# A change to a kernel

A Trainium2 kernel in Tile. Each change is traced through the code before it is run; then its result is given, and at the end why.

## The inputs

From the reference program:

~~~python
D_MODEL = 1024
BATCH = 1
SEQ = 1024
DEPTH = 1
N_META = 16
GDN_HEADS = D_MODEL // 256
GDN_DK = 128
GDN_DV = 128
FOX_HEADS = D_MODEL // 128
FOX_DH = 64
D_MIX = GDN_HEADS * GDN_DV + FOX_HEADS * FOX_DH
CONV_K = 4
CHUNK = 64
BLOCK_Q = 128
D_FF = -(-8 * D_MODEL // (3 * 256)) * 256
EPS = 1e-6
MASK_VALUE = -1e30
GDN_QKV = 2 * GDN_HEADS * GDN_DK + GDN_HEADS * GDN_DV
IN_SIZES = (GDN_HEADS * GDN_DK, GDN_HEADS * GDN_DK, GDN_HEADS * GDN_DV, GDN_HEADS * GDN_DV,
            GDN_HEADS, GDN_HEADS,
            FOX_HEADS * FOX_DH, FOX_HEADS * FOX_DH, FOX_HEADS * FOX_DH, FOX_HEADS)
D_IN = sum(IN_SIZES)
IN_SPLITS = tuple(int(s) for s in np.cumsum(IN_SIZES)[:-1])
kernel_name = "hymba_gdn_fox_hybrid_layer"
_drawn_inputs = setup_inputs
def setup_inputs(seed: int = 0) -> dict:
    key = jax.random.key(seed)
    ks = jax.random.split(key, 15)
    nrm = jax.random.normal
    dt = jnp.exp(jax.random.uniform(ks[6], (DEPTH, GDN_HEADS), minval=math.log(1e-3), maxval=math.log(1e-1)))
    return {
        "x": nrm(ks[0], (BATCH, SEQ, D_MODEL), jnp.float32),
        "meta_tokens": nrm(ks[1], (N_META, D_MODEL), jnp.float32),
        "attn_norm_w": 1.0 + 0.02 * nrm(ks[2], (DEPTH, D_MODEL), jnp.float32),
        "w_in": nrm(ks[3], (DEPTH, D_MODEL, D_IN), jnp.float32) * D_MODEL ** -0.5,
        "conv_w": nrm(ks[4], (DEPTH, CONV_K, GDN_QKV), jnp.float32) * CONV_K ** -0.5,
        "a_log": jnp.log(jax.random.uniform(ks[5], (DEPTH, GDN_HEADS), minval=1.0, maxval=16.0)),
        "dt_bias": dt + jnp.log(-jnp.expm1(-dt)),
        "gdn_norm_w": 1.0 + 0.02 * nrm(ks[7], (DEPTH, GDN_DV), jnp.float32),
        "fgate_b": 2.0 + 0.5 * nrm(ks[8], (DEPTH, FOX_HEADS), jnp.float32),
        "w_out": nrm(ks[9], (DEPTH, D_MIX, D_MODEL), jnp.float32) * D_MIX ** -0.5,
        "ffn_norm_w": 1.0 + 0.02 * nrm(ks[10], (DEPTH, D_MODEL), jnp.float32),
        "w_gate": nrm(ks[11], (DEPTH, D_MODEL, D_FF), jnp.float32) * D_MODEL ** -0.5,
        "w_up": nrm(ks[12], (DEPTH, D_MODEL, D_FF), jnp.float32) * D_MODEL ** -0.5,
        "w_down": nrm(ks[13], (DEPTH, D_FF, D_MODEL), jnp.float32) * D_FF ** -0.5,
        "final_norm_w": 1.0 + 0.02 * nrm(ks[14], (D_MODEL,), jnp.float32),
    }
def setup_inputs(seed=0):
    import zlib
    import numpy as np
    out = dict(_drawn_inputs(seed))
    spreads = {}
    factors = {'attn_norm_w': 3.374, 'gdn_norm_w': 6.799, 'ffn_norm_w': 11.542, 'final_norm_w': 8.258}
    for name, (base, spread) in spreads.items():
        noise = np.random.default_rng([zlib.crc32(name.encode()), seed]).standard_normal(out[name].shape)
        drawn = base * np.exp(spread * noise) if base else spread * noise
        out[name] = __import__('jax').numpy.asarray(drawn.astype(out[name].dtype))
    for name, factor in factors.items():
        out[name] = (out[name] * factor).astype(out[name].dtype)
    return out
~~~

## The kernel

This version passes the check below. Parts that the changes do not touch are left out, as marked.

~~~python
import math
from contextlib import ExitStack, nullcontext
import concourse.bass as bass
import concourse.tile as tile
from concourse import mybir
from concourse._compat import with_exitstack
from concourse.masks import make_identity
F32 = mybir.dt.float32
F32R = mybir.dt.float32r
AF = mybir.ActivationFunctionType
ALU = mybir.AluOpType
AX = mybir.AxisListType
P = 128
D = 1024
KT = D // P
NM = 16
S = 1024
T = NM + S
NT = S // P
GH = 4
FH = 8
DH = 64
DFF = 2816
NFF = DFF // P
EPS = 1e-6
WMAX = 1056
GQ, GK, GV, GZ, FQ, FK, FV = 0, 512, 1024, 1536, 2056, 2568, 3080
TCH = ((0, 348), (348, 346), (694, 346))
GRP = 4
LV0 = (76.0, 119.0)
LAT = 0.4
ATT0 = 9.0
# ... lines 33 to 39 stand in the diff
        self.t = 0.0
        self.eng = {"act": 0.0, "dve": 0.0, "pool": 0.0}
        self.chains = []
        self.fill = None
        self.fill_at = 0.0
    def pe(self, us):
        self.t += us
        return self.t
    def on(self, eng, us, ready=None):
        self.eng[eng] = max(self.eng[eng], self.t) + us
        return max(self.eng[eng], (self.t if ready is None else ready) + us) + LAT
    def add(self, gen, ready=0.0, front=False):
        self.chains.insert(0 if front else len(self.chains), [gen, ready])
    def step_fill(self):
        r = "end" if self.fill is None else next(self.fill, "end")
        if r == "end":
            self.fill = None
        self.fill_at = r if isinstance(r, float) else 0.0
        return self.fill is not None
    def run(self, until):
        while not until():
            due = [c for c in self.chains if c[1] <= self.t]
            if not due and self.fill_at <= self.t and self.step_fill():
# ... lines 63 to 78 left out
def tile_hymba_layer(ctx, tc, x, meta, attn_norm_w, w_in, conv_w, a_log, dt_bias, gdn_norm_w,
                     fgate_b, w_out, ffn_norm_w, w_gate, w_up, w_down, final_norm_w, out):
# ... lines 81 to 84 left out
    const = ctx.enter_context(tc.tile_pool(name="const", bufs=1))
    dram = ctx.enter_context(tc.tile_pool(name="dram", bufs=1, space=bass.MemoryType.DRAM))
    ps = ctx.enter_context(tc.tile_pool(name="ps", bufs=1, space=bass.MemoryType.PSUM))
# ... lines 88 to 104 left out
    for _ in range(WARM):
        nc.tensor.matmul(warm[:, :P], ones, ones, start=True, stop=True)
    triu = const.tile([P, P], F32, name="triu")
    nc.gpsimd.memset(triu, 1.0)
    nc.gpsimd.affine_select(triu, triu, pattern=[[1, P]], compare_op=ALU.is_ge, fill=0.0,
                            base=0, channel_multiplier=-1)
    mhalf = const.tile([P, 32], F32, name="mhalf")
    nc.gpsimd.memset(mhalf, -0.5)
    rinv = const.tile([P, FH, NT], F32, name="rinv")
    gc_d = dram.tile([GH, S], F32, name="gc_d")
    rk_d = dram.tile([GH, T], F32, name="rk_d")
    rec_d = dram.tile([NT, P, 8, GH, P], F32, name="rec_d")
    ad_d = dram.tile([2, 4, 2, NT, 32, 32], F32, name="ad_d")
    ud_d = dram.tile([2, 4, 32, 2, NT, 32], F32, name="ud_d")
    am_d = dram.tile([GH, NM, NM], F32, name="am_d")
    um_d = dram.tile([GH, NM, NM], F32, name="um_d")
    q_d = dram.tile([4, 2, P, S], F32, name="q_d")
    k_d = dram.tile([4, P, 2, T], F32, name="k_d")
    v_d = dram.tile([FH, T, P], F32, name="v_d")
# ... lines 124 to 131 stand in the diff
        return cast
    def load_w(parts, name):
        n = sum(m for _, m in parts)
        raw = wraw.tile([P, WMAX], F32, tag="raw", name=f"raw_{name}")
        o = 0
        for src, m in parts:
            d = raw[:, o:o + m]
            if len(src.shape) == 3:
                d = d.rearrange("p (k c) -> p k c", k=src.shape[1])
            nc.sync.dma_start(d, src)
            o += m
        hi = wsp.tile([P, WMAX], F32R, tag="whi", name=f"whi_{name}")
        lo = wsp.tile([P, WMAX], F32R, tag="wlo", name=f"wlo_{name}")
        split(hi[:, :n], lo[:, :n], raw[:, :n])
        return hi, lo
    def win_block(c0, n, name):
        ws = ([], [])
        for i in range(2):
            k0 = KT // 2 * i
            hl = load_w([(w_in_v[:, k0:k0 + KT // 2, c0:c0 + n], KT // 2 * n)], f"{name}_{i}")
            for o, t in zip(ws, hl):
# ... lines 153 to 160 left out
    od = PeOrder()
# ... lines 162 to 168 left out
    def inv_rms(dst, ssq, n, scale, tmp):
        nc.vector.tensor_scalar(tmp, ssq, scale, EPS, op0=ALU.mult, op1=ALU.add)
        nc.gpsimd.tensor_tensor(dst, tmp, mhalf[:tmp.shape[0], :n], op=ALU.pow)
    def bcast(ap, shape):
        return ap.to_broadcast(shape) if hasattr(ap, "to_broadcast") else ap.broadcast_to(shape)
    uctx = ExitStack()
    upool = uctx.enter_context(tc.tile_pool(name="upool", bufs=1, side="right"))
    uh = upool.tile([P, KT, T], F32R, name="uh")
    ul = upool.tile([P, KT, T], F32R, name="ul")
    gplc = ExitStack()
    gpool = gplc.enter_context(tc.tile_pool(name="gpool", bufs=1))
    pre = ExitStack()
    xp = pre.enter_context(tc.tile_pool(name="xp", bufs=3))
    xc = pre.enter_context(tc.tile_pool(name="xc", bufs=1))
    nwb = xc.tile([P, D], F32, name="nwb")
    x0 = xp.tile([P, D], F32, tag="xt", name="xt_0")
    nc.sync.dma_start(x0, x[0:P])
    nc.sync.dma_start(nwb, attn_norm_w[0].partition_broadcast(P))
    def norm_to(src, rows, wb, hi, lo, col, pool, nm):
        junk = pool.tile([P, D], F32, tag="junk", name=f"jk_{nm}")
        st = pool.tile([P, 4], F32, tag="st", name=f"st_{nm}")
        nc.scalar.activation(junk[:rows], src[:rows], AF.Square, accum_out=st[:rows, 0:1])
        inv_rms(st[:rows, 2:3], st[:rows, 0:1], 1, 1.0 / D, st[:rows, 1:2])
        xn = pool.tile([P, D], F32, tag="xn", name=f"xn_{nm}")
        nc.vector.scalar_tensor_tensor(xn[:rows], src[:rows], st[:rows, 2:3], wb[:rows],
                                       op0=ALU.mult, op1=ALU.mult)
        for g in range(2):
            pt = ps_t(f"pt_{nm}_{g}")
            pv = pt.rearrange("p (a b) -> p a b", a=4)[:, :, :rows]
            for i in range(4):
                k = 4 * g + i
                nc.tensor.transpose(pv[:, i, :], xn[:rows, P * k:P * k + P], ident[:rows, :rows])
            split_dst = (hi[:, 4 * g:4 * g + 4, col:col + rows], lo[:, 4 * g:4 * g + 4, col:col + rows])
            split(split_dst[0], split_dst[1], pv)
# ... lines 203 to 216 left out
    fr = gpool.tile([P, NT + 1, FH], F32, name="fr")
    nc.gpsimd.memset(gt[:, NT], 0.0)
    nc.gpsimd.memset(fr[:, NT], 0.0)
    zp = pre.enter_context(tc.tile_pool(name="zp", bufs=2))
    def load_norm(t):
        rows = NM if t < 0 else P
        if t:
            xt = xp.tile([P, D], F32, tag="xt", name=f"xt_{t}")
# ... lines 225 to 229 left out
    def gate_out(t, acc, pool, tag, h0):
        zt = pool.tile([P, 4, 2, DH], F32, tag=tag, name=f"zt{h0}_{t}")
        zt = zt.rearrange("p a b c -> p (a b c)")[:, :256].rearrange("p (h c) -> p h c", h=2)
        nc.scalar.activation(zt, acc[:, :256].rearrange("p (h c) -> p h c", h=2), AF.Silu)
        nc.gpsimd.tensor_tensor(zt, zt, gnw[:, None, :].broadcast_to([P, 2, P]), op=ALU.mult)
        nc.sync.dma_start(rec_d[t, :, 7, h0:h0 + 2], zt)
    w = None
    for t in range(NT):
        load_norm(t)
        if w is None:
            w = win_block(GZ + 256, 264, "z1")
            nc.sync.dma_start(gnw, gdn_norm_w[0].partition_broadcast(P))
# ... lines 242 to 247 left out
    pre.close()
    def softplus(y, n, nm):
        a = gpool.tile([P, (NT + 1) * FH], F32, tag="spa", name=f"spa_{nm}")[:, :(NT + 1) * n].rearrange("p (t h) -> p t h", h=n)
        b = gpool.tile([P, (NT + 1) * FH], F32, tag="spb", name=f"spb_{nm}")[:, :(NT + 1) * n].rearrange("p (t h) -> p t h", h=n)
        u = gpool.tile([P, (NT + 1) * FH], F32, tag="spu", name=f"spu_{nm}")[:, :(NT + 1) * n].rearrange("p (t h) -> p t h", h=n)
        l = gpool.tile([P, (NT + 1) * FH], F32, tag="spl", name=f"spl_{nm}")[:, :(NT + 1) * n].rearrange("p (t h) -> p t h", h=n)
        V = nc.vector
        V.scalar_tensor_tensor(a, y, -1.0, y, op0=ALU.mult, op1=ALU.min)
        nc.scalar.activation(a, a, AF.Exp)
        V.tensor_scalar(u, a, 1.0, None, op0=ALU.add)
        nc.scalar.activation(l, u, AF.Ln)
        V.scalar_tensor_tensor(b, u, -1.0, a, op0=ALU.add, op1=ALU.subtract)
# ... lines 260 to 262 left out
        V.tensor_scalar(a, y, 0.0, None, op0=ALU.max)
# ... lines 264 to 267 left out
    nc.sync.dma_start(gsm[:, 0:4], a_log[0].partition_broadcast(P))
    nc.sync.dma_start(gsm[:, 4:8], dt_bias[0].partition_broadcast(P))
    nc.sync.dma_start(gsm[:, 8:16], fgate_b[0].partition_broadcast(P))
# ... lines 271 to 278 left out
    nc.vector.tensor_scalar(beta, beta, 1.0, None, op0=ALU.add)
# ... lines 280 to 282 left out
    nc.vector.tensor_add(ya, gt[:, :, 4:8], gsm[:, None, 4:8].broadcast_to([P, NS, GH]))
    gl = softplus(ya, GH, "g")
    nc.vector.tensor_mul(gl, gl, nea[:, None, :].broadcast_to([P, NS, GH]))
# ... lines 286 to 318 left out
    nc.sync.dma_start(gcmr, gcm_d.partition_broadcast(NM))
    fp = uctx.enter_context(tc.tile_pool(name="fp", bufs=2, side="right"))
    fvc = ExitStack()
    fvp = fvc.enter_context(tc.tile_pool(name="fvp", bufs=3, side="right"))
    gpc = ExitStack()
    ip = gpc.enter_context(tc.tile_pool(name="ip", bufs=1, side="right"))
    gp = gpc.enter_context(tc.tile_pool(name="gp", bufs=1))
# ... lines 326 to 336 left out
    def conv_silu(w, m0, m, dst, nm):
        xt = gp.tile([P, 3 + T], F32, tag="cx", bufs=2, name=f"cx_{nm}")
        nc.gpsimd.memset(xt[:, 0:3], 0.0)
        for c0, n in TCH:
            acc = proj_fm(w, m0, c0, n, f"pj_{nm}_{c0}")
            nc.scalar.copy(xt[:, 3 + c0:3 + c0 + n], acc[:, :n])
        y = gp.tile([P, T], F32, tag="cy", name=f"cy_{nm}")
        nc.vector.tensor_scalar(y, xt[:, 0:T], cw[:, 0, m:m + 1], None, op0=ALU.mult)
        for i in range(1, 4):
            nc.vector.scalar_tensor_tensor(y, xt[:, i:i + T], cw[:, i, m:m + 1], y,
                                           op0=ALU.mult, op1=ALU.add)
        nc.scalar.activation(dst, y, AF.Silu)
    def tr8(src, nm):
        pts = []
        for g in range(2):
            pt = ps_t(f"tr_{nm}_{g}")
            for i in range(4):
                c = NM + P * (4 * g + i)
                nc.tensor.transpose(pt[:, P * i:P * i + P], src[:, c:c + P], ident)
# ... lines 356 to 359 left out
    def gdn_pre(h, kq, vt):
# ... lines 361 to 363 left out
        sq = gp.tile([P, S], F32, tag="sq", name=f"sq_{h}")
        for g, pt in enumerate(tr8(kq[:, 0], f"k{h}")):
            nc.scalar.copy(ktok[:, 4 * g:4 * g + 4], v3(pt, 4))
        nc.scalar.activation(sq, ktok.rearrange("p t c -> p (t c)"), AF.Square)
        nc.vector.tensor_reduce(stat[:, 0:NT], v3(sq), AX.X, ALU.add)
# ... lines 369 to 373 left out
        sq = gp.tile([P, S], F32, tag="sq", name=f"sqm_{h}")
        nc.scalar.activation(sq[:NM, :P], mkv[:, 0], AF.Square, accum_out=stat[:NM, NT:NT + 1])
        sq = gp.tile([P, S], F32, tag="sq", name=f"sqq_{h}")
        for g, pt in enumerate(tr8(kq[:, 1], f"q{h}")):
            nc.scalar.activation(sq[:, 512 * g:512 * g + 512], pt, AF.Square)
        nc.vector.tensor_reduce(stat[:, NS:NS + NT], v3(sq), AX.X, ALU.add)
        nc.vector.tensor_scalar(stat, stat, EPS, None, op0=ALU.add)
# ... lines 381 to 391 left out
        nc.sync.dma_start(rkr, rk_d[h].partition_broadcast(P))
        nc.vector.tensor_mul(kq[:, 0], kq[:, 0], rkr)
        gcr = gp.tile([P, NT, P], F32, tag="gcr", name=f"gcr_{h}")
        nc.sync.dma_start(gcr, gc_d[h].partition_broadcast(P).rearrange("p (t c) -> p t c", c=P))
        e = gp.tile([P, NT, P], F32, tag="e", name=f"e_{h}")
        nc.vector.tensor_sub(e, gcr, gcs[:, 0:NT, h:h + 1].broadcast_to([P, NT, P]))
# ... lines 398 to 422 left out
        nc.gpsimd.tensor_tensor(ktok, ktok, kf[:, :, None].broadcast_to([P, NT, P]), op=ALU.mult)
        vtok = gp.tile([P, NT, P], F32, tag="sq", name=f"vtok_{h}")
# ... lines 425 to 446 left out
    V = nc.vector
    def invert(a, u, pr, n, rows):
        for i in range(1, n):
            m = rows(i)
            V.tensor_tensor(pr[:, 0:m, 0:i + 1], u[:, 0:m, 0:i + 1],
                            a[:, i:i + 1, 0:i + 1].broadcast_to([u.shape[0], m, i + 1]), op=ALU.mult)
            V.tensor_reduce(u[:, 0:m, i], pr[:, 0:m, 0:i + 1], AX.X, ALU.add)
# ... lines 454 to 499 left out
    gpc.close()
    akc = ExitStack()
    ak = akc.enter_context(tc.tile_pool(name="ak", bufs=1))
    lvc = ExitStack()
    lp = lvc.enter_context(tc.tile_pool(name="lp", bufs=1))
    def b3(col):
        return col[:, :, None].broadcast_to([col.shape[0], col.shape[1], P])
    def levels(hp):
# ... lines 508 to 516 left out
        for b in range(4):
            r = slice(32 * b, 32 * b + 32)
# ... lines 519 to 521 left out
        rq_ = [(slice(32 * b, 32 * b + 32), slice(32 * b + 32, 32 * b + 64), b) for b in (0, 2)]
        v4 = lambda ap: ap.rearrange("p (h t c) -> p h t c", h=2, t=NT)
        yield LV0[hp]
        py = v4(ps_s(f"py_{hp}"))
# ... lines 526 to 535 left out
        py = v4(ps_s(f"pu_{hp}"))
# ... lines 537 to 546 left out
        lo, hi = slice(0, 64), slice(64, 128)
        t2s = {}
        def up2(i, t0):
            h = 2 * hp + i
            p2 = ps_s(f"py2_{h}_{t0}").rearrange("p (a t c) -> p a t c", a=2, t=4)
            for t in range(4):
                nc.tensor.transpose(p2[lo, 0, t], u[lo, i, t0 + t, lo], ident[lo, lo])
            for t in range(4):
                nc.tensor.matmul(p2[lo, 1, t], na[hi, i, t0 + t, lo], u[hi, i, t0 + t, hi],
# ... lines 556 to 558 left out
            nc.scalar.copy(t2, p2[lo])
            t2s[i, t0] = t2, od.on("act", 0.5)
        def up3(i, t0):
            h, ts = 2 * hp + i, slice(t0, t0 + 4)
            t2, _ = t2s[i, t0]
            p3 = ps_t(f"py3_{h}_{t0}").rearrange("p (a t c) -> p a t c", a=2, t=4)
            for t in range(4):
                nc.tensor.matmul(p3[lo, 0, t], t2[:, 0, t], t2[:, 1, t], start=True, stop=True,
                                 tile_position=(0, 0))
            od.pe(0.45)
            V.tensor_copy(u[lo, i, ts, hi], p3[lo, 0])
            od.on("dve", 0.35)
            ub = lp.tile([P, 4, P], F32, tag="ub", bufs=2, name=f"ub_{h}_{t0}")
            nc.gpsimd.tensor_tensor(ub, u[:, i, ts], b3(beta[:, ts, h]), op=ALU.mult)
            nc.sync.dma_start(rec_d[ts, :, 3, h].rearrange("t p c -> p t c"), ub)
# ... lines 574 to 583 left out
    scc = ExitStack()
# ... lines 585 to 598 left out
    def fox_proj(dst, chunks, off, scale, nm):
        for b in range(2):
            w = fox_w.pop(0)
            for i in range(2):
                m = 2 * b + i
                for ci, (c0, n) in enumerate(chunks):
                    if (i, ci) == (0, 1):
                        fox_load()
                    acc = ps_mm(f"pj_{nm}{m}_{c0}")
# ... lines 608 to 612 left out
                    hl = fp.tile([P, 2, 348], F32R, tag="fhl", name=f"fhl_{nm}{m}_{c0}")
                    nc.scalar.activation(hl[:, 0, :n], acc[:, :n], AF.Copy, scale=scale)
                    nc.vector.scalar_tensor_tensor(hl[:, 1, :n], acc[:, :n], scale, hl[:, 0, :n].bitcast(F32),
                                                   op0=ALU.mult, op1=ALU.subtract)
                    last[0] = nc.sync.dma_start(dst(m)[:, :, c0 - off:c0 - off + n], hl[:, :, :n].bitcast(F32))
# ... lines 618 to 621 left out
    def meta_state():
        mkv = sp.tile([P, 2, GH, P], F32, tag="ra", bufs=2, name="mkv")[:NM]
        nc.sync.dma_start(mkv, mkv_d.rearrange("h s a c -> s a h c"))
        yield od.t + 5.0
        ub = ak.tile([NM, GH, NM], F32, name="ubm")
        V.tensor_mul(ub, umt, beta[:NM, NT, :, None].broadcast_to([NM, GH, NM]))
        pv = ps_s("pvm")
        for h in range(GH):
            nc.tensor.matmul(pv[:NM, P * h:P * h + P], ub[:, h], mkv[:, 1, h], start=True, stop=True)
# ... lines 631 to 642 left out
    def chunk(t):
        h3 = lambda ap: ap.rearrange("p (h c) -> p h c", h=GH)
        ra = sp.tile([P, 2, GH, P], F32, tag="ra", bufs=2, name=f"ra_{t}")
        nc.sync.dma_start(ra, rec_d[t, :, 1:3])
# ... lines 647 to 652 left out
        kt, vtk, ub, ktd, qt, qkd = ra[:, 0], ra[:, 1], rb[:, 0], rb[:, 1], rc[:, 0], rc[:, 1]
        s = st["s"]
        p1 = ps_s(f"p1_{t}")
        for h in range(GH):
            nc.tensor.matmul(p1[:, P * h:P * h + P], kt[:, h], s[:, h], start=True, stop=True)
        od.pe(0.87)
        r = sp.tile([P, GH, P], F32, tag="r", bufs=1, name=f"r_{t}")
        for h in range(GH):
            V.scalar_tensor_tensor(r[:, h], p1[:, P * h:P * h + P], negc_[:, t, h:h + 1], vtk[:, h],
                                   op0=ALU.mult, op1=ALU.add)
        yield od.on("dve", 1.1)
        p2n = ps_s(f"pvn_{t}")
        for h in range(GH):
            nc.tensor.matmul(p2n[:, P * h:P * h + P], ub[:, h], r[:, h], start=True, stop=True)
# ... lines 667 to 688 left out
        od.add(chunk_out(t, oc, zt), od.on("act", 0.5))
        yield rdy
    def chunk_out(t, oc, zt):
        h3 = lambda ap: ap.rearrange("p (h c) -> p h c", h=GH)
        sq = cp.tile([P, GH, P], F32, tag="osq", bufs=2, name=f"osq_{t}")
        nc.scalar.activation(sq, oc, AF.Square)
        os = cp.tile([P, 3, GH], F32, tag="os", bufs=2, name=f"os_{t}")
        V.tensor_reduce(os[:, 0], sq, AX.X, ALU.add)
# ... lines 697 to 708 left out
        cols = slice(P * t, P * t + P)
        split(ogh[:, :, cols], ogl[:, :, cols], h3(pt))
        outs_left.discard(t)
    ccol = gpool.tile([P, FH, NT], F32, name="ccol")
    def csum():
        yf = gpool.tile([P, NS, FH], F32, name="yf")
        nc.vector.scalar_tensor_tensor(yf, fr, -1.0, gsm[:, None, 8:16].broadcast_to([P, NS, FH]),
                                       op0=ALU.mult, op1=ALU.subtract)
        lf = softplus(yf, FH, "f")
        cs = gpool.tile([P, NS, FH], F32, name="cs")
# ... lines 719 to 724 left out
        car = gpool.tile([P, NT + 1, FH], F32, name="car")
# ... lines 726 to 728 left out
        nc.vector.tensor_add(cs[:, 0:NT], car[:, 0:NT], pc[:, 0:64].rearrange("p (t h) -> p t h", h=FH))
# ... lines 730 to 736 left out
        nc.tensor.transpose(pc2[:FH, P:P + NM], cs[:NM, NT, :], ident[:NM, :NM])
        crow = gpool.tile([64, P + NM], F32, tag="rows", name="crow")
        nc.vector.tensor_copy(crow[:, :P], pc2[:64, :P])
        nc.vector.tensor_copy(crow[:FH, P:], pc2[:FH, P:P + NM])
        nc.sync.dma_start(c_d[:, NM:T].rearrange("h (t c) -> h t c", c=P), crow[:, :P])
        nc.sync.dma_start(c_d[:, 0:NM], crow[:FH, P:])
    def fox():
# ... lines 744 to 751 left out
        for b in (1, 0):
            n = 256 + 8 * b
            w = fox_w.pop(0)
            for t in range(-1, NT):
# ... lines 756 to 760 left out
                vt = fvp.tile([P, 4, 2, DH], F32R, tag="fvt", name=f"fvt{b}_{t}")
                av = acc[:rows, :256].rearrange("p (h d) -> p h d", d=DH)
                split(vt[:rows, :, 0], vt[:rows, :, 1], av)
# ... lines 764 to 767 left out
        fvc.close()
        yield from fox_proj(lambda m: k_d[m], TCH, 0, 1.0, "fk")
        od.add(csum(), od.t + 8.0)
        yield from fox_proj(lambda m: q_d[m].rearrange("a p c -> p a c"), ((NM, 342), (NM + 342, 342), (NM + 684, 340)), NM, -DH ** -0.5, "fq")
    lv_left, outs_left = {0, 1}, set(range(NT))
    for hp in range(2):
        od.add(levels(hp), LV0[hp] - 8.0)
    od.fill = fox()
    peo = ExitStack()
    peo.enter_context(tc.manual_schedule(engines={mybir.EngineType.PE}))
    od.run(lambda: not lv_left)
    lvc.close()
    ogc = ExitStack()
    ogp = ogc.enter_context(tc.tile_pool(name="og", bufs=1))
    ogh = ogp.tile([P, GH, S], F32R, name="ogh")
    ogl = ogp.tile([P, GH, S], F32R, name="ogl")
    sp = scc.enter_context(tc.tile_pool(name="sp", bufs=1))
    cp = scc.enter_context(tc.tile_pool(name="cp", bufs=1, side="right"))
    od.add(scan(), od.t + 4.0, front=True)
    od.run(lambda: not outs_left)
    scc.close()
    while od.step_fill():
        pass
    uctx.close()
    alc = ExitStack()
    al_ = alc.enter_context(tc.tile_pool(name="al", bufs=1))
    atc = ExitStack()
    ap_ = atc.enter_context(tc.tile_pool(name="ap", bufs=1, side="right"))
    ap2 = atc.enter_context(tc.tile_pool(name="ap2", bufs=1, side="right"))
    rsum = ap_.tile([P, FH, NT], F32, name="rsum")
# ... lines 798 to 801 left out
    def att_head(h):
        m, hb = h // 2, h % 2
        rows = slice(DH * hb, DH * hb + DH)
# ... lines 805 to 807 left out
        nc.sync.dma_start(cr, c_d[h].partition_broadcast(P))
        for i in range(2):
            half = slice(DH * i, DH * i + DH)
# ... lines 811 to 818 left out
    def scores(h, g, hd, out):
        m, rows, kk, sa, cr, vt, vmt = hd
        nk = GRP * (g + 1)
        nm = f"{g}_{h}"
        for j in range(GRP * g, nk):
            n = NM + P * (j + 1)
            pr = ap_.tile([P, NM + P * nk], F32, tag=f"pr{g}", bufs=7, name=f"pr_{nm}_{j}")
            bi = ap_.tile([P, T], F32, tag="bi", bufs=3, name=f"bi_{nm}_{j}")
            if h == 0 and j % 2:
                nc.scalar.activation(bi[:, :n], cr[:, :n], AF.Identity, bias=ccol[:, h, j:j + 1], scale=-1.0)
            else:
                nc.gpsimd.tensor_tensor(bi[:, :n], ccol[:, h, j:j + 1].broadcast_to([P, n]), cr[:, :n],
# ... lines 831 to 834 left out
            sm = ap_.tile([P, 8], F32, tag="sm", bufs=4, name=f"sm_{nm}_{j}")
# ... lines 836 to 838 left out
            for i in range(np_):
                a, b = step * i, min(n, step * i + step)
                yield s_free[0]
                sc = ps_s(f"sc_{nm}_{j}_{i}")
# ... lines 843 to 845 left out
                V.tensor_tensor_reduce(out=pr[:, a:b], in0=sc[:, :b - a], in1=bi[:, a:b], scale=1.0,
                                       scalar=3e38 if i == 0 else sm[:, i - 1:i], op0=ALU.add, op1=ALU.min,
# ... lines 848 to 853 left out
        if nk == NT:
            od.add(att_sums(h), od.t + 4.0)
# ... lines 856 to 862 left out
    def values(h, g, hd, pts):
        m, rows, kk, sa, cr, vt, vmt = hd
        nk = GRP * (g + 1)
        nm = f"{g}_{h}"
        box = []
        for kt in range(-1, nk):
# ... lines 869 to 871 left out
            pt = ps_t(f"pt_{nm}_{kt}")
# ... lines 873 to 875 left out
            q = slice(P * j0, 512)
            if kt < 0:
                ph = pl = phm
                split(ph[:NM], pl[32:32 + NM], pt[:NM])
            else:
                ph = ap2.tile([P, 512], F32R, tag="ph", bufs=3, name=f"ph_{nm}_{kt}")
                pl = ap2.tile([P, 512], F32R, tag="pl", bufs=3, name=f"pl_{nm}_{kt}")
                split(ph[:, q], pl[:, q], pt[:, q])
            rdy = od.on("dve", (512 - P * j0) / 960 + 0.07, od.on("act", (512 - P * j0) / 1200 + 0.06))
            def av(kt=kt, ph=ph, pl=pl, q=q, rows_k=rows_k):
                if kt < 0:
                    po = ps_v(f"po_{nm}")
# ... lines 888 to 895 left out
                if kt == nk - 1:
                    oa = ap2.tile([P, 512], F32, tag="oa", bufs=2, name=f"oa_{nm}")
                    nc.scalar.copy(oa, po)
                    od.on("act", 0.5)
                    for i in range(2):
                        nc.sync.dma_start(o_d[i, m, rows, 512 * g:512 * g + 512],
                                          oa[DH * i:DH * i + DH])
            avq.append((rdy, av))
            yield from av_step(2)
    def attention():
        groups = [(h, g) for h in range(FH) for g in range(NT // GRP)]
        hds, ptl, pos = {}, {}, [0.0]
        def score_stream():
            for i, (h, g) in enumerate(groups):
                if h not in hds:
                    with tc.issue_after(last[0].ins) if h == 1 else nullcontext():
# ... lines 912 to 934 left out
    def att_sums(h):
        V.reciprocal(rinv[:, h], rsum[:, h])
        yield od.t + 1.0
    h_d = dram.tile([NT, P, D], F32, name="h_d")
    def norm2(src, wb, dst, pool, nm):
        sst = pool.tile([P, 4], F32, tag="st2", bufs=2, name=f"st2_{nm}")
        nc.scalar.activation(dst, src, AF.Square, accum_out=sst[:, 0:1])
        inv_rms(sst[:, 2:3], sst[:, 0:1], 1, 1.0 / D, sst[:, 1:2])
        V.scalar_tensor_tensor(dst, src, sst[:, 2:3], wb, op0=ALU.mult, op1=ALU.mult)
    def wout_w(k0, nb):
        return w_out[P * k0:P * k0 + 256, 512 * nb:512 * nb + 512].rearrange("(k p) n -> p k n", p=P)
    wo0c = ExitStack()
    wo = wo0c.enter_context(tc.tile_pool(name="wo0", bufs=1))
    wvs = {}
    def wout_block(k0, nb):
        ws = ([], [])
        for i in range(2):
            hl = load_w([(wout_w(k0 + 2 * i, nb), 1024)], f"wo{k0}_{nb}{i}")
            for o, t in zip(ws, hl):
                o.extend(t[:, 512 * k:512 * k + 512] for k in range(2))
        return ws
    def wout_gdn(nb, tt):
        if tt == 0:
            wvs[nb] = wout_block(0, nb)
        wv = wvs[nb]
        cols, nbc = slice(P * tt, P * tt + P), slice(512 * nb, 512 * nb + 512)
        ht = wo.tile([P, 512], F32, tag="ht", bufs=5, name=f"ht_{tt}_{nb}")
        nc.sync.dma_start(ht, x[cols, nbc])
        acc = ps_mm(f"wog_{tt}_{nb}")
        yield from mm3g(acc, [(ogh[:, k, cols], ogl[:, k, cols], wv[0][k], wv[1][k]) for k in range(4)], 0.2135)
        V.tensor_add(ht, acc, ht)
        nc.sync.dma_start(h_d[tt, :, nbc], ht)
        yield od.on("dve", 0.6)
    tiles = [(nb, tt) for nb in range(2) for tt in range(NT)]
    def wout_gdn_all(part):
        for nb, tt in part:
            yield from wout_gdn(nb, tt)
    od.fill = wout_gdn_all(tiles[:len(tiles) - RES])
    od.add(attention(), od.t + ATT0)
# ... lines 974 to 1003 stand in the diff
    def chunked(nm, ps):
        t = {(p, f0): dram.tile([P, n, H], F32, name=f"{nm}_{p}{f0}") for p in ps for f0, n in CH}
        return t, {(p, f0 + i): t[p, f0][:, i] for p in ps for f0, n in CH for i in range(n)}
    ao_c, ao_d = chunked("ao", ORD)
# ... lines 1008 to 1048 stand in the diff
        acc = ps_mm(f"wof_{tt}_{nb}")
        mm3(acc, [(oh[:, k], ol[:, k], wv[0][k], wv[1][k]) for k in range(4)])
        hb = ht[:, H * nb:H * nb + H]
# ... lines 1052 to 1058 stand in the diff
    def u_blocks(tt):
        xn, cols = xns[tt], slice(P * (tt % 4), P * (tt % 4) + P)
        pts = []
        for g in range(2):
            pt = ps_t(f"u2t_{tt}_{g}").rearrange("p (a b) -> p a b", a=4)
            for i in range(4):
                k = 4 * g + i
                nc.tensor.transpose(pt[:, i], xn[:, P * k:P * k + P], ident)
            pts.append(pt)
        def put(p, src, eng=None):
            hi, lo = (t[:, :, cols] for t in uo[p])
# ... lines 1070 to 1076 stand in the diff
            tops[tt] = br
            return
        b12, t2, t3 = (wo_tile(f"ub{i}", [P, 4, P], 1, tt) for i in range(3))
        t1, t4 = tops[tt - 4]
        V.tensor_tensor(t1, pts[0], t1, op=ALU.subtract)
        nc.scalar.copy(b12, pts[0])
        V.tensor_tensor(t2, pts[1], t1, op=ALU.subtract)
        put("p6", t2)
        V.tensor_tensor(t3, pts[1], b12, op=ALU.subtract)
        put("p3", pts[1])
        G.tensor_tensor(t4, t4, t2, op=ALU.subtract)
        put("p7", t3)
        put("p5", t1, G)
        put("p4", t4, G)
    f1 = [None]
    wops = {(m, j): {} for m in "gu" for j in range(NF)}
    def w_split(m, j, p, src, pool, bufs):
        hi, lo = (pool.tile([P, H], F32R, tag=f"w{c}", bufs=bufs, name=f"w{c}_{m}{j}_{p}") for c in "hl")
        split(hi, lo, src)
        wops[m, j][p] = (hi, lo)
    def w_raw(t, v, f):
        nc.sync.dma_start(t.rearrange("p (k c) -> p k c", k=KT), v[:, :, P * f:P * f + P])
    def w_ops(v, j, m):
        r0, r1 = (f1[0].tile([P, D], F32, tag="raw", bufs=4, name=f"raw_{m}{j}_{i}") for i in range(2))
        for r, f in ((r0, j), (r1, j + NF)):
            w_raw(r, v, f)
        a11, a12, a21, a22 = r0[:, :H], r0[:, H:], r1[:, :H], r1[:, H:]
        s2, s3, s4 = (f1[0].tile([P, H], F32, tag=f"ws{i}", bufs=2, name=f"ws{i}_{m}{j}") for i in range(3))
        V.tensor_tensor(s3, a11, a21, op=ALU.subtract)
        V.tensor_tensor(a21, a21, a22, op=ALU.add)
        V.tensor_tensor(s2, a21, a11, op=ALU.subtract)
# ... lines 1108 to 1114 stand in the diff
        for k in range(4):
            c = slice(P * k, P * k + P)
            for i, (a, b) in enumerate(((wh, uh_), (wh, ul_), (wl, uh_))):
                nc.tensor.matmul(dst, a[:, c], b[:, k], start=(first and k == 0 and i == 0),
                                 stop=(k == 3 and i == 2), skip_group_check=not first)
    def down_sums(j):
        q0, q1 = (f1[0].tile([P, D], F32, tag="raw", bufs=4, name=f"raw_d{j}_{i}") for i in range(2))
        for q, f in ((q0, j), (q1, j + NF)):
            nc.sync.dma_start(q, w_down[P * f:P * f + P])
        b11, b12, b21, b22 = q0[:, :H], q0[:, H:], q1[:, :H], q1[:, H:]
        t3 = f1[0].tile([P, H], F32, tag="dt3", bufs=1, name=f"dt3_{j}")
        G.tensor_tensor(t3, b22, b12, op=ALU.subtract)
        G.tensor_tensor(b12, b12, b11, op=ALU.subtract)
        G.tensor_tensor(b22, b22, b12, op=ALU.subtract)
        G.tensor_tensor(b21, b21, b22, op=ALU.subtract)
        for p, t in (("p7", t3), ("p5", b12), ("p6", b22), ("p4", b21)):
            nc.sync.dma_start(wt_d[p, j], t)
    sbs, bks = {}, {(m, j): {} for m in "gu" for j in range(NF)}
    def ffn_bank(m, j, p):
        b, c = bks[m, j], {"p1": "a", "p2": "a", "p6": "b", "p7": "b", "p5": "d", "p3": "d", "p4": "e"}[p]
# ... lines 1135 to 1140 left out
    def ffn_evict(m, j, p, b):
        sbs.setdefault((m, j), {})
        if p in ("p6", "p2"):
            for c in "xyzw" if m == "g" else "xyz":
                if c not in sbs[m, j]:
                    sbs[m, j][c] = f1[0].tile([P, H], F32, tag=f"{m}{c}", bufs=2, name=f"{m}{c}_{j}")
        elif p == "p1" and not sbs[m, j]:
            sbs[m, j]["x"] = f1[0].tile([P, H], F32, tag=f"{m}x", bufs=2, name=f"{m}x_{j}")
        t, gs, us = sbs[m, j], sbs["g", j], sbs.get(("u", j))
        if p == "p1":
            nc.scalar.copy(t["x"], b)
        elif p == "p2":
# ... lines 1153 to 1156 left out
        else:
            d, o = {"p6": ("y", "x"), "p7": ("x", "x"), "p5": ("z", "x"), "p3": ("y", "y"), "p4": ("x", "x")}[p]
            V.tensor_add(t[d], b, t[o])
            if p in ("p5", "p3", "p4"):
                if m == "g":
                    nc.scalar.activation(gs[d], gs[d], AF.Silu)
                else:
                    G.tensor_tensor(gs[d], gs[d], us[d], op=ALU.mult)
    def act_sums(j):
        gs, us = sbs["g", j], sbs["u", j]
        a11, a12, a21, a22 = gs["w"], gs["x"], gs["y"], gs["z"]
        s2, s3, s4 = us["x"], us["y"], us["z"]
        G.tensor_tensor(s3, a11, a21, op=ALU.subtract)
        G.tensor_tensor(a21, a21, a22, op=ALU.add)
        G.tensor_tensor(s2, a21, a11, op=ALU.subtract)
        G.tensor_tensor(s4, a12, s2, op=ALU.subtract)
        for p, t in zip(ORD, (a11, s2, a12, s3, a21, a22, s4)):
            nc.sync.dma_start(ao_d[p, j], t)
    def ffn_in(j, done, gens=None):
        gens = gens or {"g": w_ops(w_g_v, j, "g"), "u": w_ops(w_u_v, j, "u")}
        units = [(p, m) for p in ORD for m in "gu"]
        if done:
            units = [("p2", "g"), ("p2", "u")] + [x for x in units if x not in done and x[0] != "p2"]
        for p, m in units:
            while p not in wops[m, j]:
                next(gens[m])
# ... lines 1183 to 1206 stand in the diff
            ffn_evict(m, 0, p, ffn_bank(m, 0, p))
# ... lines 1208 to 1236 stand in the diff
                    src = w_down[P * (fb + f0):P * (fb + f0 + n), c].rearrange("(f p) c -> p f c", p=P)
                else:
# ... lines 1239 to 1252 stand in the diff
            nc.sync.dma_start(hs[t], h_d[t])
        fnw = f3.tile([P, D], F32, name="fnw")
        nc.sync.dma_start(fnw, final_norm_w.partition_broadcast(P))
        def down3(dst, op, t, first, i, cont):
            f, (ah, al), (wh, wl) = op
            c = slice(P * t, P * t + P)
            for n, (a, b) in enumerate(((ah, wh), (ah, wl), (al, wh))):
                nc.tensor.matmul(dst, a[:, f, c], b[:, f], start=(first and i == 0 and n == 0),
                                 stop=(i == NF - 1 and n == 2), skip_group_check=cont)
        def final(t):
            y = f3.tile([P, D], F32, tag="y", bufs=3, name=f"y_{t}")
            if t != 3:
                norm2(hs[t], fnw, y, f3, f"o{t}")
                nc.sync.dma_start(out[P * t:P * t + P], y)
                return
            sst = f3.tile([P, 6], F32, name="sst")
# ... lines 1269 to 1272 left out
            inv_rms(sst[:, 4:5], sst[:, 2:3], 1, 1.0 / D, sst[:, 3:4])
# ... lines 1274 to 1276 left out
        def evict(p, bk, t):
            u = t + 4
            if p == "p1":
                nc.scalar.copy(es[t], bk[t])
            elif p == "p6":
                V.tensor_add(ys[t], bk[t], es[t])
                G.tensor_tensor(hs[t][:, hi_], hs[t][:, hi_], ys[t], op=ALU.add)
            elif p == "p2":
                V.tensor_add(hs[t][:, lo_], bk[t], hs[t][:, lo_])
            elif p == "p7":
                V.tensor_add(es[t], bk[t], es[t])
                for c in (hi_, lo_):
                    G.tensor_tensor(hs[u][:, c], hs[u][:, c], es[t], op=ALU.add)
            elif p == "p5":
                V.tensor_add(hs[u][:, hi_], bk[t], hs[u][:, hi_])
            elif p == "p4":
# ... lines 1293 to 1298 left out
        for n, p in enumerate(PH2):
            s = "y" if p in ("p6", "p7", "p4") else "x"
            first = p in ("p1", "p6", "p5", "p4")
            if first:
                if s == "x":
                    sets[s] = [ps_s(f"x{p}{t}") for t in range(2)] + [ps_v(f"x{p}{t}") for t in range(2, 4)]
                else:
                    sets[s] = [ps_t(f"y{p}{t}") for t in range(3)] + [bank("mm", 1, f"y{p}3")]
            bk = sets[s]
            if p == "p3":
                for t in range(4):
                    for i, op in enumerate(ops):
                        down3(bk[t], op, t, first, i, not first)
                    evict(p, bk, t)
                continue
            for i, op in enumerate(ops):
                for t in range(4):
                    down3(bk[t], op, t, first, i, not first)
# ... lines 1317 to 1322 stand in the diff
def kernel(**inputs):
    import numpy as np
    import concourse.bacc as bacc
    from concourse.bass_utils import run_bass_kernel_spmd
    nc = bacc.Bacc("TRN2", target_bir_lowering=False, num_devices=1, dynamic_dma_scratch_size=1024)
    arrays, args = {}, []
    for name in _INS:
        a = np.ascontiguousarray(inputs[name])
        arrays[f"in_{name}_dram"] = a
        args.append(nc.dram_tensor(f"in_{name}_dram", a.shape, mybir.dt.from_np(a.dtype), kind="ExternalInput").ap())
    for i, (shape, dtype) in enumerate(_OUTS):
        args.append(nc.dram_tensor(f"out_{i}_dram", shape, mybir.dt.from_np(np.dtype(dtype)),
                                   kind="ExternalOutput").ap())
    with tile.TileContext(nc, schedule_with_timeline_sim=True) as tc:
        tile_hymba_layer(tc, *args)
    r = run_bass_kernel_spmd(nc, [arrays], core_ids=[0])
    return r.results[0]["out_0_dram"]
~~~

## The check

Each version is built for the chip and then run in the instruction-level simulator with its race detector on. The run must end, and the outputs must be finite and agree with the reference within bounds. A version can fail by a data race, a semaphore race, a deadlock, NaN or inf, wrong values, a read of memory that it has not written, or a refusal by the build. The simulator fills memory that was never written with NaN and refuses most reads of bytes that still belong to an earlier tile. Tile gives a tile its slot at its first write; tiles of one tag take their slots in the order in which the code first writes them, while other ready work may be reordered; a deadlock over slots is found when the kernel is built.

## Change 1, to the kernel above

~~~diff
--- before.py
+++ after.py
@@ -33,7 +33,7 @@
 LEAD = 0.6
 CO = 3.0
 RES = 6
-ORDER = (0, 1, 4, 5, 2, 3, 6, 7)
+ORDER = (0, 4, 1, 5, 2, 6, 3, 7)
 WARM = 24
 class PeOrder:
     def __init__(self):
@@ -124,8 +124,8 @@
     c_d = dram.tile([FH, T], F32, name="c_d")
     o_d = dram.tile([2, 4, P, S], F32, name="o_d")
     wrc = ExitStack()
-    wraw = wrc.enter_context(tc.tile_pool(name="wraw", bufs=2))
-    wsp = wrc.enter_context(tc.tile_pool(name="wsp", bufs=4))
+    wraw = wrc.enter_context(tc.tile_pool(name="wraw", bufs=2, side="right"))
+    wsp = wrc.enter_context(tc.tile_pool(name="wsp", bufs=4, side="right"))
     def split(dst_hi, dst_lo, src):
         cast = nc.scalar.copy(dst_hi, src)
         nc.vector.tensor_sub(dst_lo, src, dst_hi.bitcast(F32))
@@ -974,30 +974,52 @@
     od.run(lambda: not od.chains)
     while od.step_fill():
         pass
-    rbk = {}
-    def row_scale(tt, pool):
-        rx = pool.tile([P, 4, P], F32, tag="rx", name=f"rx_{tt}")
-        nc.gpsimd.tensor_copy(rx.rearrange("p m (i c) -> p (m i) c", i=2),
-                              rinv[:, :, tt:tt + 1].broadcast_to([P, FH, DH]))
+    atc.close()
+    G = nc.gpsimd
+    woc = ExitStack()
+    wo2 = woc.enter_context(tc.tile_pool(name="wo1", bufs=1, side="right", reuse_waits="tile"))
+    turn, rbk, pre_u = {}, {}, {}
+    def wo_tile(tag, shape, bufs, nm, dt=F32, slot=None):
+        turn[tag] = turn.get(tag, -1) + 1
+        return wo2.tile(shape, dt, tag=slot or f"{tag}_{turn[tag] % bufs}", name=f"{tag}_{nm}")
+    def row_scale(tt):
+        rx = wo_tile("rx", [P, 4, P], 1, tt, slot="ub0_0")
+        G.tensor_copy(rx.rearrange("p m (i c) -> p (m i) c", i=2), rinv[:, :, tt:tt + 1].broadcast_to([P, FH, DH]))
         pt = ps_s(f"rbt_{tt}").rearrange("p (a b) -> p a b", a=4)
         for m in range(4):
             nc.tensor.transpose(pt[:, m], rx[:, m], ident)
         rbk[tt] = pt
-    for tt in ORDER[:2]:
-        row_scale(tt, wo)
+    def prep(tt):
+        cols = slice(P * tt, P * tt + P)
+        oh, ol = (wo_tile(t, [P, 4, P], 2, tt, F32R) for t in ("oh", "ol"))
+        of = wo_tile("of", [P, 8, P], 2, tt)
+        nc.sync.dma_start(of, o_d[:, :, :, cols].rearrange("i k p c -> p (i k) c"))
+        G.tensor_tensor(of[:, 0:4], of[:, 0:4], of[:, 4:8], op=ALU.add)
+        row_scale(tt)
+        V.tensor_mul(of[:, 0:4], rbk[tt], of[:, 0:4])
+        cast = split(oh, ol, of[:, 0:4])
+        pre_u[tt] = (oh, ol)
+        return cast
+    def load_h(tt):
+        ht = wo_tile("hst", [P, D], 2, tt)
+        nc.sync.dma_start(ht, h_d[tt])
+        pre_u[tt] += (ht,)
+    nwb2 = wo2.tile([P, D], F32, name="nwb2")
+    nc.sync.dma_start(nwb2, ffn_norm_w[0].partition_broadcast(P))
     od.fill = wout_gdn_all(tiles[len(tiles) - RES:])
     wfs = [wout_block(4, 0)]
+    for _ in range(26):
+        od.step_fill()
+    casts = [prep(tt) for tt in ORDER[:2]]
     while od.step_fill():
         pass
     peo.close()
     rot[0] = 1
     wo0c.close()
     alc.close()
-    atc.close()
     ogc.close()
     akc.close()
     gplc.close()
-    G = nc.gpsimd
     H, NF = 512, NFF // 2
     ORD = ("p1", "p6", "p2", "p7", "p5", "p4", "p3")
     CH = ((0, 4), (4, 4), (8, 3))
@@ -1008,41 +1030,14 @@
     wt_c, wt_d = chunked("wt", ("p5", "p6", "p7", "p4"))
     w_g_v = w_gate.rearrange("(k p) n -> p k n", p=P)
     w_u_v = w_up.rearrange("(k p) n -> p k n", p=P)
-    uoc, pfc, woc, f1c = ExitStack(), ExitStack(), ExitStack(), ExitStack()
-    uop = uoc.enter_context(tc.tile_pool(name="uop", bufs=1, side="right", reuse_waits="tile"))
-    uo = {p: tuple(uop.tile([P, 4, H], F32R, name=f"u{c}_{p}") for c in "hl") for p in ORD}
-    pfp = pfc.enter_context(tc.tile_pool(name="pf", bufs=1, side="right", reuse_waits="tile"))
-    wo = woc.enter_context(tc.tile_pool(name="wo1", bufs=1, reuse_waits="tile"))
-    nwb2 = wo.tile([P, D], F32, name="nwb2")
+    uoc, pfc, f1c = ExitStack(), ExitStack(), ExitStack()
+    uop = uoc.enter_context(tc.tile_pool(name="uop", bufs=1, reuse_waits="tile"))
+    uop.tile([P, 120], F32, name="upad")
+    def blk(c, p, nm=None):
+        return uop.tile([P, 4, H], F32R, tag=f"u{c}_{p}", name=nm or f"u{c}_{p}")
+    uo = {p: tuple(blk(c, p) for c in "hl") for p in ORD}
+    pfp = pfc.enter_context(tc.tile_pool(name="pf", bufs=1, reuse_waits="tile"))
     xns = {}
-    turn = {}
-    def wo_tile(tag, shape, bufs, nm, dt=F32):
-        turn[tag] = turn.get(tag, -1) + 1
-        return wo.tile(shape, dt, tag=f"{tag}_{turn[tag] % bufs}", name=f"{tag}_{nm}")
-    sq = [P, 4, P]
-    def lay(pool, items):
-        for tag, shape, dt in items:
-            pool.tile(shape, dt, tag=tag, name=f"lay_{tag}")
-    lay(wo, [(f"br{g}_{i}", sq, F32) for g in range(2) for i in range(2)]
-        + [(f"xn2_{i}", [P, D], F32) for i in range(2)] + [(f"ub{i}_0", sq, F32) for i in range(3)]
-        + [(f"hst_{i}", [P, D], F32) for i in range(2)] + [("rx", sq, F32), ("gap", [P, 296], F32), ("ol_1", sq, F32R),
-           ("ol_0", sq, F32R), ("oh_0", sq, F32R), ("oh_1", sq, F32R), ("of_0", [P, 8, P], F32),
-           ("of_1", [P, 8, P], F32)])
-    pre_u = {}
-    def prep(tt):
-        cols = slice(P * tt, P * tt + P)
-        ht = wo_tile("hst", [P, D], 2, tt)
-        oh, ol = (wo_tile(t, [P, 4, P], 2, tt, F32R) for t in ("oh", "ol"))
-        of = wo_tile("of", [P, 8, P], 2, tt)
-        nc.sync.dma_start(of, o_d[:, :, :, cols].rearrange("i k p c -> p (i k) c"))
-        G.tensor_tensor(of[:, 0:4], of[:, 0:4], of[:, 4:8], op=ALU.add)
-        if tt not in rbk:
-            row_scale(tt, wo)
-        V.tensor_mul(of[:, 0:4], rbk[tt], of[:, 0:4])
-        cast = split(oh, ol, of[:, 0:4])
-        nc.sync.dma_start(ht, h_d[tt])
-        pre_u[tt] = (oh, ol, ht)
-        return cast
     def out_fox(tt, nb):
         oh, ol, ht = pre_u[tt]
         wv = wfs[nb]
@@ -1052,7 +1047,7 @@
         V.tensor_add(hb, acc, hb)
         if nb:
             xn = wo_tile("xn2", [P, D], 2, tt)
-            norm2(ht, nwb2, xn, wo, f"f{tt}")
+            norm2(ht, nwb2, xn, wo2, f"f{tt}")
             nc.sync.dma_start(h_d[tt], ht)
             xns[tt] = xn
     tops = {}
@@ -1070,7 +1065,7 @@
             nc.scalar.copy(hi, src)
             (eng or V).tensor_tensor(lo, src, hi.bitcast(F32), op=ALU.subtract)
         if tt < 4:
-            br = [wo_tile(f"br{g}", [P, 4, P], 2, tt) for g in range(2)]
+            br = [wo_tile(f"br{g}", [P, 4, P], 1, tt) for g in range(2)]
             for g, p in enumerate(("p1", "p2")):
                 put(p, pts[g])
                 nc.scalar.copy(br[g], pts[g])
@@ -1108,7 +1103,7 @@
         V.tensor_tensor(s4, a12, s2, op=ALU.subtract)
         for p, src in zip(ORD, (a11, s2, a12, s3, a21, a22, s4)):
             if p not in wops[m, j]:
-                w_split(m, j, p, src, f1[0], 8)
+                w_split(m, j, p, src, f1[0], 7)
             yield
     def block3(dst, p, wop, first):
         (wh, wl), (uh_, ul_) = wop, uo[p]
@@ -1183,24 +1178,26 @@
             ffn_evict(m, j, p, ffn_bank(m, j, p))
         act_sums(j)
     with tc.manual_schedule(engines={mybir.EngineType.PE}):
-        cast = prep(ORDER[0])
-        nc.sync.dma_start(nwb2, ffn_norm_w[0].partition_broadcast(P))
-        prep(ORDER[1])
-        with tc.issue_after(cast.ins):
+        for tt in ORDER[:2]:
+            load_h(tt)
+        with tc.issue_after(casts[0].ins):
             wfs.append(wout_block(4, 1))
         for i, tt in enumerate(ORDER):
             out_fox(tt, 0)
             if i >= 2:
                 u_blocks(ORDER[i - 2])
+            if i == NT - 1:
+                u_blocks(ORDER[i - 1])
             out_fox(tt, 1)
             if i + 2 < NT:
                 prep(ORDER[i + 2])
+                load_h(ORDER[i + 2])
             if i == 3:
                 for m, v in (("g", w_g_v), ("u", w_u_v)):
                     r = wraw.tile([P, WMAX], F32, tag="raw", name=f"raw_{m}")[:, :D]
                     w_raw(r, v, 0)
-                    w_split(m, 0, "p1", r[:, :H], pfp, 2)
-        u_blocks(ORDER[6])
+                    for p, src in (("p1", r[:, :H]), ("p2", r[:, H:])):
+                        w_split(m, 0, p, src, pfp, 4)
         done = [("p1", "g"), ("p1", "u")]
         for p, m in done:
             sbs[m, 0] = {"x": pfp.tile([P, H], F32, name=f"{m}x0")}
@@ -1208,29 +1205,29 @@
         u_blocks(ORDER[7])
         woc.close()
         wrc.close()
-        f1[0] = f1c.enter_context(tc.tile_pool(name="f1", bufs=1, reuse_waits="tile"))
-        f1[0].tile([P, 56], F32, name="pad")
+        f1[0] = f1c.enter_context(tc.tile_pool(name="f1", bufs=1, side="right", reuse_waits="tile"))
+        f1[0].tile([P, 64], F32, name="pad")
         f1[0].tile([P, D], F32, tag="raw", bufs=4, name="lay_raw")
         for c in "hl":
-            f1[0].tile([P, H], F32R, tag=f"w{c}", bufs=8, name=f"lay_w{c}")
+            f1[0].tile([P, H], F32R, tag=f"w{c}", bufs=7, name=f"lay_w{c}")
         gens = {m: w_ops(v, 0, m) for m, v in (("g", w_g_v), ("u", w_u_v))}
         for j in range(NF):
             ffn_in(j, () if j else done, None if j else gens)
             down_sums(j)
-        f1c.close()
-        pfc.close()
-        uoc.close()
-        f2 = ctx.enter_context(tc.tile_pool(name="f2", bufs=1, side="right", reuse_waits="tile"))
-        f3 = ctx.enter_context(tc.tile_pool(name="f3", bufs=1, reuse_waits="tile"))
         lo_, hi_ = slice(0, H), slice(H, D)
         wd_src = {"p1": (0, lo_), "p2": (NF, lo_), "p3": (NF, hi_)}
+        SETS = (("p6", "p2"), ("p7", "p5"), ("p4", "p3"))
+        raws = [None]
         cnt = [0]
         def down_ops(p):
             out = []
             for f0, n in CH:
-                i, c3 = cnt[0] % 2, cnt[0] % 3
+                k = cnt[0]
                 cnt[0] += 1
-                ra, rw = (f2.tile([P, 4, H], F32, tag=f"r{c}{i}", name=f"r{c}_{p}{f0}") for c in "aw")
+                if k < len(CH) or k % 3 == 0:
+                    ra, rw = (blk(c, "p1", f"r{x}_{p}{f0}").bitcast(F32) for c, x in ("ha", "lw"))
+                else:
+                    ra, rw = (raws[0].tile([P, 4, H], F32, tag=f"r{x}{k % 3}", name=f"r{x}_{p}{f0}") for x in "aw")
                 nc.sync.dma_start(ra[:, :n], ao_c[p, f0])
                 if p in wd_src:
                     fb, c = wd_src[p]
@@ -1239,14 +1236,18 @@
                     src = wt_c[p, f0]
                 nc.sync.dma_start(rw[:, :n], src)
                 q = []
-                for r, c in ((ra, "a"), (rw, "w")):
-                    hi, lo = (f2.tile([P, 4, H], F32R, tag=f"{c}{x}{c3}", name=f"{c}{x}_{p}{f0}") for x in "hl")
+                for r, c, sl in zip((ra, rw), "aw", SETS[k % 3]):
+                    hi, lo = (blk(x, sl, f"{c}{x}_{p}{f0}") for x in "hl")
                     split(hi[:, :n], lo[:, :n], r[:, :n])
                     q.append((hi, lo))
                 out += [(f, *q) for f in range(n)]
             return out
         PH2 = ("p1", "p6", "p2", "p7", "p5", "p4", "p3")
         ops = down_ops(PH2[0])
+        f1c.close()
+        pfc.close()
+        f3 = ctx.enter_context(tc.tile_pool(name="f3", bufs=1, side="right", reuse_waits="tile"))
+        raws[0] = f3
         hs = [f3.tile([P, D], F32, name=f"hs{t}") for t in range(NT)]
         es, ys = ([f3.tile([P, H], F32, name=f"{c}s{t}") for t in range(4)] for c in "ey")
         for t in range(NT):
@@ -1317,6 +1318,7 @@
             ops = down_ops(PH2[n + 1])
             for t in range(4):
                 evict(p, bk, t)
+        uoc.close()
 _INS = ["x", "meta_tokens", "attn_norm_w", "w_in", "conv_w", "a_log", "dt_bias", "gdn_norm_w", "fgate_b",
         "w_out", "ffn_norm_w", "w_gate", "w_up", "w_down", "final_norm_w"]
 _OUTS = [((1, 1024, 1024), "float32")]
~~~

### Trace

1. The hunks, in order.
 - `ORDER` becomes (0,4,1,5,2,6,3,7).
 - `wraw` and `wsp` move to the right side.
 - `atc.close()` comes earlier. `wo2` (right) opens there. `row_scale` is rewritten in place, `prep` and `nwb2` move up, `load_h` is split out of `prep`, and the first two preps follow 26 fill steps. `rx` shares tag `ub0_0`.
 - `uop` and `pf` move left, `uop` gains `upad` and explicit tags through `blk`, and the `lay` calls go.
 - `norm2` uses `wo2`; `br` drops to one buffer.
 - `w_split` in f1 takes 7 buffers.
 - The main loop calls `load_h` separately, runs `u_blocks(ORDER[6])` at i=7, and pre-splits p1 and p2 into `pfp` with 4 buffers.
 - f1 moves right. `down_ops` takes raws from `uh_p1`/`ul_p1` or f3, and splits into the other uo tags. `uoc.close()` goes last.

2. Does the new `ORDER` feed `tops` in time? `u_blocks(4)` reads `tops[0]`, from position 0; 5, 6 and 7 read 1, 2 and 3, each one position earlier. Each top comes directly before its bottom, so one slot each of `br0_0` and `br1_0` is enough. `br` for tt=1 waits for `put("p5", t1, G)` and `put("p4", t4, G)` of tt=4, and these need only pts already transposed by PE. No cycle.

3. Early p1 matmuls: are all of `uo["p1"]`'s columns written? p1 comes from `put(p, pts[g])` under `if tt < 4`, columns 128*(tt%4). Tile 3 is `ORDER[6]`, and `if i == NT - 1: u_blocks(ORDER[i - 1])` precedes the p1 matmuls. All four column blocks exist. Tile 7 writes no p1.

4. `xn2` has two slots by parity. At i=2, `u_blocks(ORDER[0])` is traced before `out_fox(ORDER[2],1)` writes `xn2_0`. At i=7, `xn2_0` holds tile 3 (written at i=6) and `xn2_1` holds tile 6 until `u_blocks(ORDER[5])`; only afterwards does `out_fox(7,1)` write `xn2_1`. This holds.

5. `hst`, `oh`, `ol`, `of`: preps 0 and 4 take indices 0 and 1. At i=0, after both `out_fox(0,·)`, `prep(1)` takes index 0 again. `load_h` appends ht: `pre_u[tt] += (ht,)` makes the three-tuple that `oh, ol, ht = pre_u[tt]` unpacks. Both calls precede `out_fox` for the same tt, at the start and at each i+2<8. `h_d[4]`'s second half is written by the last six gdn tiles (nb=1, tt 2..7), and `load_h(4)` is traced after `while od.step_fill(): pass`. So the early `prep`, which leaves `h_d` alone, reads nothing unwritten.

6. `o_d` and `rinv` for the early preps: `od.run(lambda: not od.chains)` has ended before them, and `att_sums` is a chain that writes `rinv` on VectorE. The `o_d` writes are traced in `values`; the tail of `avq` is in lines left out, but the parent also transposed `rinv` products at this place, and its `o_d` reads followed only wout work. The fill produces gdn tiles, not `o_d`.

7. Can prep transposes in the middle of a gdn accumulation harm it? `mm3g` accumulates in an `ps_mm` bank; `row_scale` writes an `ps_s` bank. The Trainium skill's PSUM page limits a first-matmul's clearing to its own bank and quadrants, so the open sum keeps its bits. If 26 steps exhausted the fill, `step_fill` returns without error.

8. `rx` in slot `ub0_0`: rx(0), then rx(4), which waits for four PE transposes of rx(0), already earlier in PE order. In the loop at i=3: `u_blocks(ORDER[1]=4)` writes b12, t3 reads it, then prep writes rx. At i=5, b12 waits for the rx transposes traced at i=4, before the u transposes. PE never waits on something behind it. Shapes are both [P,4,P] F32.

9. Pool stacks. Right: wraw, wsp, then upool, fp, fvp, ip, cp, ap, ap2 come and go above. `atc.close()` pops the top; wo2 goes on; `woc.close()` then `wrc.close()` are in reverse order; then f1, later f3. Left: wo0, al, og, ak, gpool close in order, then uop, pf. `pfc.close()` leaves uop at the top. `wo` still means wo0 for the last `ht` tiles, as the new pool has another name. Good.

10. Space, in bytes. wraw+wsp: 8448+33792=42240. wo2: nwb2 4096, oh/ol 8192, of 8192, ub 6144, hst 8192, xn2 8192, br 4096 = 47104. uop: 114688+480=115168. pf: 16384+4096=20480. The sum is 224992, plus `st2` and const. The parent: 42240+54432+114688+12288=223648 plus the same, so growth is 1344. Visible const tiles (`triu` 512, `mhalf` 128, `rinv` 256) plus `ident` and `ones`, about 512 each if 128 wide, are about 1.9 KB, giving roughly 226.9 KB against 229376 less whatever scratch takes. Other const tiles may be in lines left out, so the total stays open but fits what is printed. f1 phase: 256+16384+28672+12288+2048+28672=88320, plus 135648 = 223968, lower. f3: about 98304+115168, lower. wo2 opens while left still holds wo0 and og, but it replaces ap/ap2, whose pr, bi, ph, pl and oa alone are 72768, above 47104.

11. p2 pre-split: `r` is W block 0 with k outer, so `r[:, H:]` is k=4..7, equal to a12, which ORD zips with p2. Tags wh/wl get four tiles in four buffers. `w_ops` skips p1 and p2 by `if p not in wops[m, j]`. `ffn_in` at j=0 takes p2 first and finds it; for p6 two `next` calls reach it. Seven buffers: splits are written g,u alternately in use order, so a slot is always freed by an earlier matmul.

12. `down_ops`: `for c, x in ("ha", "lw")` unpacks to (h,a) and (l,w). k=0,1,2 all use `uh_p1`/`ul_p1` raws, so `raws[0]` being None is not met: the condition is `k < len(CH)`. k=3 is p1 again, k=4 and 5 use f3, assigned by `raws[0] = f3` before the second call. The split targets are p6/p2, p7/p5, p4/p3: twelve distinct slots, none of them p1. k=1's raw waits for k=0's splits, which wait only for ffn matmuls and earlier readers. k=3's targets wait for phase p1 matmuls of chunk 0, traced before `ops = down_ops(PH2[n + 1])`. No cycle.

13. Are the raws legal? The F32R tile is bitcast to F32, DMA writes `[:, :n]`, and `split` reads `[:, :n]`; for n=3 the matmuls use f<3 only. Splits write as F32R, as the fp32r operands had before. `ao_c` and `wt_c` are written in `act_sums` and `down_sums` through views of the same DRAM tiles. `uoc.close()` stands after the last phase; p3 takes `continue`, so no eighth call occurs.

14. `upad` and `pad` are never written and never read. The other removed `lay` tiles only placed tags. `issue_after(casts[0].ins)` points at an ACT copy already traced, so the added edge runs forward only.

15. Weighing: no ordering, value or lifetime fault survived. The riskiest new access is the DMA into `uh_p1`/`ul_p1` while ffn still reads p1; `blk`'s shared tag `u{c}_{p}` with one buffer makes it wait for release. The remaining doubt is the 1344 bytes of growth against unseen const tiles. The forecast is a pass.

Verdict before the run: it passes the check (chance of passing: 82 in 100).

### Result

The version passed the check. It also gave the right result on a Trainium2 chip.

## Why change 1 passed

A near version produced NaN or inf:

~~~text
NonfiniteError: h_d_5017 has 65536 nan elements, 50%
~~~

From that version to this one:

~~~diff
--- before.py
+++ after.py
@@ -992,5 +992,4 @@
     def prep(tt):
         cols = slice(P * tt, P * tt + P)
-        ht = wo_tile("hst", [P, D], 2, tt)
         oh, ol = (wo_tile(t, [P, 4, P], 2, tt, F32R) for t in ("oh", "ol"))
         of = wo_tile("of", [P, 8, P], 2, tt)
@@ -1000,7 +999,10 @@
         V.tensor_mul(of[:, 0:4], rbk[tt], of[:, 0:4])
         cast = split(oh, ol, of[:, 0:4])
+        pre_u[tt] = (oh, ol)
+        return cast
+    def load_h(tt):
+        ht = wo_tile("hst", [P, D], 2, tt)
         nc.sync.dma_start(ht, h_d[tt])
-        pre_u[tt] = (oh, ol, ht)
-        return cast
+        pre_u[tt] += (ht,)
     nwb2 = wo2.tile([P, D], F32, name="nwb2")
     nc.sync.dma_start(nwb2, ffn_norm_w[0].partition_broadcast(P))
@@ -1177,4 +1179,6 @@
         act_sums(j)
     with tc.manual_schedule(engines={mybir.EngineType.PE}):
+        for tt in ORDER[:2]:
+            load_h(tt)
         with tc.issue_after(casts[0].ins):
             wfs.append(wout_block(4, 1))
@@ -1188,4 +1192,5 @@
             if i + 2 < NT:
                 prep(ORDER[i + 2])
+                load_h(ORDER[i + 2])
             if i == 3:
                 for m, v in (("g", w_g_v), ("u", w_u_v)):
~~~

The easiest place to break was the early `prep` of tiles 0 and 4, which now runs after only 26 fill steps. The last six gdn tiles are `nb=1`, `tt` 2 to 7, so the second half of `h_d[4]` is written inside that fill by `nc.sync.dma_start(h_d[tt, :, nbc], ht)`. In the passing version the read `nc.sync.dma_start(ht, h_d[tt])` sits in `load_h`. For tiles 0 and 4 it is called only after `while od.step_fill(): pass` has traced every `wout_gdn` write.

The near version issued this read inside `prep`. The message reports 65536 NaN elements, 50%, in `h_d`. That is 128 × 512, one column half of a [128, 1024] tile. The reader is `prep(4)`: both halves of `h_d[0]` come from tiles outside the last six, and every other `prep` is traced after the drain.

The deciding rule comes from the code together with Tile's tracing of accesses: a read depends on writes traced before it, and a write traced later is only held behind the read. The early part of `prep` needs `o_d` and `rinv`, which the finished chains produced, so it may stay early. On a chip the near version would read whatever that DRAM held (not run).

The trace in hindsight. The forecast was right. Step 5 decided it: `load_h(4)` is traced after the fill ends, while the early `prep` leaves `h_d` alone. The near version's message confirms that boundary. Step 15 ranked the `uh_p1`/`ul_p1` DMA as riskiest, although the near version failed at the access closed in step 5.

The recounted sums 224992, 223648, 1344, 223968 and 72768 hold.

Steps 6, 7 and 10 leaned on left-out lines: the `avq` tail, the `ps_s` bank and the unseen const tiles. The pass settles the space doubt of step 10. It also shows no simulated fault from the early preps. How many tiles 26 fill steps cover stays unprinted, and the placement of `load_h` makes that count irrelevant.

To carry over. When a preparation helper is hoisted into a partly drained generator, list each DRAM tensor it reads and find the trace position of every write to those bytes. A read whose writer is still in the undrained part must stay after the drain.
